# A change to a kernel

A Trainium2 kernel in Tile. Each change is traced through the code before it is run; then its result is given, and at the end why.

## The inputs

From the reference program:

~~~python
D_MODEL = 1024
BATCH = 1
SEQ = 256
DEPTH = 2
HEAD_DIM = 64
N_BRANCH = 4
BRANCH_WIDTH = D_MODEL // N_BRANCH
POOL_WINDOWS = (2, 4, 8, 16)
N_POOL_GROUPS = len(POOL_WINDOWS)
POOL_GROUP = BRANCH_WIDTH // N_POOL_GROUPS
CONV_K = 3
MOBA_HEADS = BRANCH_WIDTH // HEAD_DIM
MOBA_BLOCK = 256
MOBA_TOPK = 3
MOBA_Q_CHUNK = 64
FOX_HEADS = BRANCH_WIDTH // HEAD_DIM
FOX_Q_BLOCK = 128
D_FF = 4 * D_MODEL
ROPE_THETA = 500000.0
ROPE_DIM = HEAD_DIM // 4
ALPHA = (2 * DEPTH) ** 0.25
BETA = (8 * DEPTH) ** -0.25
LN_EPS = 1e-5
FORGET_BIAS_INIT = 2.0
IN_SPLIT_WIDTHS = (BRANCH_WIDTH,) * 10 + (FOX_HEADS, N_BRANCH * D_MODEL)
IN_WIDTH = 10 * BRANCH_WIDTH + FOX_HEADS + N_BRANCH * D_MODEL
FORGET_COL0 = 10 * BRANCH_WIDTH
RET_HEADS = 4
RET_DK = 256
RET_DV = 512
RET_CHUNK = 128
ROPE_BASE = 10000.0
GN_EPS = 1e-5
NSA_HEADS = 16
NSA_KV_GROUPS = 2
NSA_HD = 64
CMP_LEN = 32
CMP_STRIDE = 16
CMP_HIDDEN = 256
SEL_BLOCK = 64
SEL_TOPK = 8
WINDOW = 512
NSA_Q_BLOCK = 64
EPS = 1e-6
def setup_inputs(seed=0):
    out = dict(first_inputs(seed))
    for name, value in second_inputs(seed + 1).items():
        if name != "x":
            out[name + "_2"] = value
    return out
def setup_inputs(seed=0):
    import zlib
    import numpy as np
    out = dict(_drawn_inputs(seed))
    spreads = {}
    factors = {'pool_scale': 8.0,
     'b_up': 5.887,
     'norm_mix_g_2': 5.122,
     'cmp_pos_k_2': 8.0,
     'cmp_pos_v_2': 8.0,
     'norm_ffn_g_2': 5.249,
     'norm_final_g_2': 5.412}
    for name, (base, spread) in spreads.items():
        noise = np.random.default_rng([zlib.crc32(name.encode()), seed]).standard_normal(out[name].shape)
        drawn = base * np.exp(spread * noise) if base else spread * noise
        out[name] = __import__('jax').numpy.asarray(drawn.astype(out[name].dtype))
    for name, factor in factors.items():
        out[name] = (out[name] * factor).astype(out[name].dtype)
    return out
~~~

## The kernel

This version passes the check below. Parts that the changes do not touch are left out, as marked.

~~~python
import math
from contextlib import ExitStack
import numpy as np
import concourse.bacc as bacc
import concourse.bass as bass
import concourse.tile as tile
from concourse import bass_utils, mybir
F32 = mybir.dt.float32
F32R = mybir.dt.float32r
BF = mybir.dt.bfloat16
I32 = mybir.dt.int32
AF = mybir.ActivationFunctionType
ALU = mybir.AluOpType
AX = mybir.AxisListType
P = 128
T = 256
D = 1024
DEPTH = 2
ALPHA = (2 * DEPTH) ** 0.25
LN_EPS = 1e-5
RMS_EPS = 1e-6
# ... lines 22 to 26 left out
FFN_H = 2816
WCOLS = 2080
WBUFS = 8
RAWBUFS = 2
# ... lines 31 to 38 left out
W1, W2 = 19, 25
L_SCR = 384
EARLY = 2
TAIL_ENG = lambda v, g: g
# ... lines 43 to 48 stand in the diff
    large = 16 + (np.log(np.maximum(d, 1) / 16.0) / math.log(8.0) * 16).astype(np.int64)
    return np.where(d < 16, d, np.minimum(large, 31))
def host_consts():
    c = {n: np.zeros((P, w), np.float32) for n, w in CONST_SHAPES}
# ... lines 53 to 58 left out
    for h in range(RET_H):
        lg = math.log(1.0 - 2.0 ** (-5.0 - h))
# ... lines 61 to 65 left out
    for j in range(2):
        for half in range(2):
            w = (2, 4, 8, 16)[2 * j + half]
            c["rcnt"][half * 64:(half + 1) * 64, j * T:(j + 1) * T] = 1.0 / np.minimum(n + 1, w)
# ... lines 70 to 90 left out
def kernel_body(tc, I, out, consts, onehot, stop=99, dbg=None):
    nc = tc.nc
    V, S, G, PE = nc.vector, nc.scalar, nc.gpsimd, nc.tensor
    mm = PE.matmul
    ctx = ExitStack()
    with ctx:
        ctx.enter_context(tc.manual_schedule())
        cp = ctx.enter_context(tc.tile_pool(name="cp", bufs=1))
        wp = ctx.enter_context(tc.tile_pool(name="wp", bufs=RAWBUFS))
        up = ctx.enter_context(tc.tile_pool(name="up", bufs=1))
        cur = {}
        sm = ctx.enter_context(tc.tile_pool(name="sm", bufs=8))
        pm = ctx.enter_context(tc.tile_pool(name="pm", bufs=3, space=bass.MemoryType.PSUM))
        pa = ctx.enter_context(tc.tile_pool(name="pa", bufs=5, space=bass.MemoryType.PSUM))
        dr = ctx.enter_context(tc.tile_pool(name="dr", bufs=1, space=bass.MemoryType.DRAM))
        cnt = [0]
        ctab = {}
        def uid():
            cnt[0] += 1
            return cnt[0]
# ... lines 111 to 123 left out
        x = cp.tile([P, 2, D], F32, name="x")
# ... lines 125 to 130 left out
        def psum(pool, name="ps"):
            return pool.tile([P, 512], F32, tag="b", name=f"{name}{uid()}")
        def work(name="w", n=512, dt=F32, shape=None, tag="w", bufs=None):
            return cur["pool"].tile(shape or [P, n], dt, tag=tag, name=f"{name}{uid()}", bufs=bufs or cur.get(tag))
        def pair_tile(name, dt=F32):
            return work(name, dt=dt, shape=[P, 2, T])
        def small(n, tag=None):
            return sm.tile([P, n], F32, tag=tag or f"s{n}", name=f"sm{uid()}", bufs=2 if n > 8 else 8)
        def two(ap):
            return ap.rearrange("p (f t) -> p f t", f=2)
        def rows(ap, r0, nk):
            return ap[r0:r0 + nk * P].rearrange("(k p) c -> p k c", p=P)
# ... lines 143 to 146 left out
        state = {"ld": 0, "sp": 0, "raw": 0, "half": 0, "calm": False}
        ada = {"done": set()}
        class Item:
# ... lines 150 to 155 left out
                self.raw = wp.tile([P, WCOLS], F32, tag="raw", name=f"raw{uid()}")[:, :self.nk * self.nc]
# ... lines 157 to 162 left out
            def split(self, eng=None):
                hk = self.nk // 2
                i = self.halves
                h = wp.tile([P, WCOLS // 2], F32R, tag="wh", name=f"wh{uid()}", bufs=WBUFS)
                l_ = wp.tile([P, WCOLS // 2], F32R, tag="wl", name=f"wl{uid()}", bufs=WBUFS)
                hv = h[:, :hk * self.nc].rearrange("p (k c) -> p k c", k=hk)
                lv = l_[:, :hk * self.nc].rearrange("p (k c) -> p k c", k=hk)
                src = self.raw[:, i * hk:(i + 1) * hk, :]
                S.activation(hv, src, AF.Copy)
                (eng or V).tensor_tensor(lv, src, hv, ALU.subtract)
                self.w += [(hv[:, k, :], lv[:, k, :]) for k in range(hk)]
                self.halves += 1
            def free(self):
                state["half"] -= 2
        def add(run, parts=None, nk=8, nc_=256, quiet=False):
# ... lines 178 to 189 left out
        def top_up(i, must=False, eng=None, limit=99):
# ... lines 191 to 229 left out
        def side(gen, period=1, delay=1):
            s = [gen, delay, period]
            sides.append(s)
            return s
        def finish(s):
            if s in sides:
                sides.remove(s)
                for _ in s[0]:
                    pass
# ... lines 239 to 279 left out
        def rowsof(hi, lo):
            return [(hi[:, k, :], lo[:, k, :]) for k in range(hi.shape[1])]
        class KOuter:
# ... lines 283 to 290 left out
            def run(self, it, u):
# ... lines 292 to 303 left out
                if self.i == self.n:
                    top_up(it.index, True, TAIL_ENG(V, G), TAIL_LIMIT)
# ... lines 306 to 312 left out
        U = {}
        def new_u():
            U["h"] = up.tile([P, 8, T], F32R, tag="uh", name=f"uh{uid()}")
            U["l"] = up.tile([P, 8, T], F32R, tag="ul", name=f"ul{uid()}")
            U["u"] = rowsof(U["h"], U["l"])
# ... lines 318 to 323 left out
        def put_half(ps, t, hf, scale, shift, eng):
            uf = work("u")
            for j in range(4):
                f = hf * 4 + j
                o, i_ = uf[:, j * P:(j + 1) * P], ps[:, j * P:(j + 1) * P]
                if eng == "V":
                    V.tensor_scalar(o, i_, scale[:, f:f + 1], 0.0 if shift is None else shift[:, f:f + 1],
                                    op0=ALU.mult, op1=ALU.add)
                elif shift is None:
                    S.activation(o, i_, AF.Copy, scale=scale[:, f:f + 1])
                else:
                    S.activation(o, i_, AF.Identity, scale=scale[:, f:f + 1], bias=shift[:, f:f + 1])
            return uf
        def split_half(uf, t, hf, eng="S"):
            c = slice(t * P, (t + 1) * P)
            uv = uf.rearrange("p (k c) -> p k c", k=4)
            oh = U["h"][:, hf * 4:hf * 4 + 4, c]
            if eng == "S":
                S.activation(oh, uv, AF.Copy)
            else:
                (V if eng == "V" else G).tensor_copy(oh, uv)
            V.tensor_tensor(U["l"][:, hf * 4:hf * 4 + 4, c], uv, oh, ALU.subtract)
        def put_u(z, t, scale, shift):
            pss = [transposed(z, hf, pm) for hf in range(2)]
            ufs = [put_half(pss[hf], t, hf, scale, shift, "SV"[hf]) for hf in range(2)]
            for hf in range(2):
                split_half(ufs[hf], t, hf)
        def split(h, l_, src, scale=None):
            if scale is None:
                S.activation(h, src, AF.Copy)
                V.tensor_tensor(l_, src, h, ALU.subtract)
            else:
                S.activation(h, src, AF.Copy, scale=scale)
                V.scalar_tensor_tensor(l_, src, scale, h, op0=ALU.mult, op1=ALU.subtract)
        def power(dst, src, s1, op1, s2, op2):
            G.tensor_scalar(dst, src, s1, s2, op0=op1, op1=op2)
            G.tensor_tensor(dst, dst, nhalf[:, 0:dst.shape[1]], ALU.pow)
        def neg_mean(s2):
            m = small(1, "nmu")
            V.tensor_scalar(m, s2[:, 0:1], s2[:, 1:2], -1.0 / D, op0=ALU.add, op1=ALU.mult)
            return m
        def ln_rstd(xt, nmu):
            junk = work("junk", D, dt=BF)
            ss = small(1, "ss")
            S.activation(junk, xt, AF.Square, bias=nmu, accum_out=ss)
            r = small(1, "rstd")
            power(r, ss, 1.0 / D, ALU.mult, LN_EPS, ALU.add)
            return r
        def rms_rstd(xt):
            ss = small(2, "ss2")
            junk = work("junk", D, dt=BF)
            for hf in range(2):
                s_ = slice(hf * 512, (hf + 1) * 512)
                S.activation(junk[:, s_], xt[:, s_], AF.Square, accum_out=ss[:, hf:hf + 1])
            r = small(1, "rstd")
            power(r, ss[:, 0:1], ss[:, 1:2], ALU.add, D * RMS_EPS, ALU.add)
            return r
        def ztile():
            return work("z", D, tag="z")
        def ln_u(t, nmu, scale, shift):
            xt = x[:, t, :]
            r = ln_rstd(xt, nmu)
            yield 1
            z = ztile()
            for hf in range(2):
                s_ = slice(hf * 512, (hf + 1) * 512)
# ... lines 390 to 403 stand in the diff
                if c == "s":
                    if i is not None:
                        top_up(i, True, S_ENG(V, G), S_LIMIT)
                else:
                    next(chains[int(c)], None)
            U["rest"] = chains
        def finish_u(t):
            for _ in U["rest"][t]:
                pass
        def columns(pool, name, pieces, n, bufs=1):
# ... lines 414 to 423 left out
            c = pool.tile([P, n], F32, name=f"{name}{uid()}", tag=name, bufs=bufs)
# ... lines 425 to 428 left out
        def bias_inputs():
            oh = work("oh", 1024, tag="z")[0:32, :]
            G.dma_start(oh, onehot)
            tab = small(NH, "tab")[0:32, :]
            G.dma_start(tab, I["rel_bias_2"])
            return oh, tab
        def bias_scratch():
            oh, tab = bias_inputs()
# ... lines 437 to 443 left out
            mm(ps[0:NH, :], tab, oh[:, 512:1024], start=True, stop=True)
# ... lines 445 to 447 left out
        def proj(src, c0, evac, uu=None, c1=None, units=2, nrow=0):
            if c1 is None:
                parts = [rows(src[:, c0:c0 + 256], nrow, 8)]
            else:
                parts = [rows(src[:, c0:c0 + P], nrow, 8), rows(src[:, c1:c1 + P], nrow, 8)]
            def run(it):
                ps = psum(pm, "pj")
                for f in range(2):
                    stat(ps[:, f * T:(f + 1) * T], it.w, f, uu() if uu else U["u"])
                    if f == 0:
                        yield 1
                evac(ps)
                yield 1
            return add(run, parts)
        def proj_tokens(src, cols, evacs, first=False):
# ... lines 463 to 468 left out
            def run0(it):
                if first:
                    finish_u(0)
# ... lines 472 to 476 left out
            def run1(it):
                one(it, 1, 0)
                if first:
                    finish_u(1)
                    state["calm"] = False
# ... lines 482 to 491 left out
        def proj_early(srcs, evacs):
            its, tk = [], []
            def one(j, t):
                ps = psum(pm, "pv")
                mov(ps[:, :256], its[j].w, 0, 256, U["u"], t, late=t == 0 and j > 0)
                S.activation(tk[j][:, t * 256:(t + 1) * 256], ps[:, :256], AF.Copy)
            def run(it):
                it.hold = True
                its.append(it)
                j = len(its) - 1
                tk.append(work("tk"))
                if j == 0:
                    finish_u(0)
                one(j, 0)
                if j + 1 < len(srcs):
                    return
                finish_u(1)
                state["calm"] = False
                for j in range(len(srcs)):
                    one(j, 1)
                    its[j].free()
                    yield 2
                for j in range(len(srcs)):
                    ps = psum(pm, "pj")
                    for f in range(2):
                        for t in range(2):
                            PE.transpose(ps[:, f * T + t * P:f * T + (t + 1) * P],
                                         tk[j][:, t * 256 + f * P:t * 256 + (f + 1) * P], ident)
                    evacs[j](ps)
                    yield 1
            for src in srcs:
                add(run, [src], quiet=True)
# ... lines 524 to 647 left out
        def begin_all(it):
# ... lines 649 to 659 left out
                        w = wp.tile([P, WCOLS // 2], F32, tag=("wh", "wl")[j // 2 % 2], name=f"aw{uid()}", bufs=WBUFS)
# ... lines 661 to 702 left out
            for t in range(2):
                xt = x[:, t, :]
# ... lines 705 to 753 left out
        def block1_layer(l):
# ... lines 755 to 814 left out
            def qk(c0, b0, s, name, then=None):
                def ev(ps):
# ... lines 817 to 835 left out
            def attention(n, q_, k_, v_, fox):
# ... lines 837 to 847 left out
                def logits(h):
# ... lines 849 to 854 left out
                    for qt, (a, b_) in enumerate(SPAN):
                        V.tensor_tensor_reduce(L[:, a:b_], ps[:, a:b_], bias.pop((h, qt)), 1.0, 3e38, ALU.add, ALU.min,
                                               sm_[:, qt:qt + 1])
                        S.activation(L[:, a:b_], L[:, a:b_], AF.Exp, scale=-1.0, bias=sm_[:, qt:qt + 1],
                                     accum_out=sm_[:, 2 + qt:3 + qt])
# ... lines 860 to 918 left out
            def pool(pps):
                pls = []
                for f in range(2):
                    pp_ = pps[f]
                    s_prev, wd, sums = pp_, 1, {}
                    for w_ in (2, 4, 8, 16):
                        if w_ > (4, 16)[f]:
                            break
                        s_ = work("ps_")[:, :272]
# ... lines 928 to 933 left out
                    for half in range(2):
                        r = slice(half * 64, half * 64 + 64)
                        s_ = sums[(2, 4, 8, 16)[2 * f + half]]
# ... lines 937 to 950 left out
            def ev_keep(name, b):
                def ev(ps):
# ... lines 953 to 991 left out
            def gate_chunk(fp, n):
                def ev(ps):
# ... lines 994 to 1022 left out
            def w_out(fp):
                add(lambda it: ko.run(it, hid[fp]), [rows(I["w_o"][l], fp * 256, 2)], 2, D)
# ... lines 1025 to 1035 left out
            w_out(0)
# ... lines 1037 to 1046 left out
            for fp in (1, 2, 3):
                w_out(fp)
            def post(t, acc, gb, lg, lb):
                xt = x[:, t, :]
                y_ = ztile()
                hs = [slice(hf * 512, (hf + 1) * 512) for hf in range(2)]
                bs = small(12, "bst")
                for hf, s_ in enumerate(hs):
                    V.tensor_tensor(y_[:, s_], acc[hf], gb[:, s_], ALU.mult)
                    V.scalar_tensor_tensor(xt[:, s_], xt[:, s_], ALPHA, y_[:, s_], op0=ALU.mult, op1=ALU.add)
                    if t == 0 or hf:
                        V.bn_stats(bs[:, hf * 6:hf * 6 + 6], xt[:, s_])
                    yield 1
                if t:
                    V.bn_stats(bs[:, 0:6], xt[:, hs[0]])
                mv = small(2, "bmv")
                V.bn_aggr(mv, bs)
                r = small(1, "rstd")
                power(r, mv[:, 1:2], LN_EPS, ALU.add, 0.0, ALU.add)
                for s_ in hs:
                    V.scalar_tensor_tensor(y_[:, s_], xt[:, s_], mv[:, 0:1], lg[:, s_], op0=ALU.subtract, op1=ALU.mult)
                yield 1
                s2 = small(2, "sum2")
                for hf, s_ in enumerate(hs):
                    V.scalar_tensor_tensor(xt[:, s_], y_[:, s_], r, lb[:, s_], op0=ALU.mult, op1=ALU.add,
                                           accum_out=s2[:, hf:hf + 1])
                st["nmu", t] = neg_mean(s2)
            def chain_mid(t):
                yield from post(t, ko.acc[t], ada[l, 2], st["lg"], st["lb"])
                yield from ln_u(t, st["nmu", t], ada[l, 4], ada[l, 3])
            def mid(it):
                for i in (2, 4, 3):
                    need(l, i)
                junction([chain_mid(0), chain_mid(1)], ORDER_MID, it.index)
                if l + 1 < DEPTH:
                    st["prep"] = side(prep_block1(l + 1), 1, 8)
                else:
                    st["prep"] = side(prep_block2(0), 1, 8)
# ... lines 1085 to 1087 left out
            def up_ev(j):
                def ev(ps):
# ... lines 1090 to 1093 left out
                    hh, hl = pair_tile("hh", F32R), pair_tile("hl", F32R)
                    S.activation(hh, two(r), AF.Square)
                    G.tensor_tensor(r, r, r, ALU.mult)
                    V.tensor_tensor(hl, two(r), hh, ALU.subtract)
                    hdn[j] = rowsof(hh, hl)
                return ev
            def up_src(j):
                return I["w_up"][l][:, j * 256:(j + 1) * 256]
            def up_chunk(j):
                proj(I["w_up"][l], j * 256, up_ev(j))
            def down_chunk(j):
                add(lambda it: ko2.run(it, hdn[j]), [rows(I["w_down"][l], j * 256, 2)], 2, D)
            proj_early([rows(up_src(j), 0, 8) for j in range(EARLY)], [up_ev(j) for j in range(EARLY)])
            for j in range(EARLY - 2):
                down_chunk(j)
            for j in range(EARLY, 16):
# ... lines 1110 to 1112 left out
                down_chunk(j - 2)
            down_chunk(14)
            down_chunk(15)
            def chain_end(t):
                yield from post(t, ko2.acc[t], ada[l, 5], st["lg"], st["lb"])
# ... lines 1118 to 1124 stand in the diff
                if l + 1 < DEPTH:
                    need(l + 1, 1)
                    need(l + 1, 0)
                junction([chain_end(0), chain_end(1)], ORDER_MID, it.index)
            add(end, quiet=True)
        prep2 = {}
        def prep_block2(l):
            yield from columns(cp, "col2", [
                v128(I["norm_mix_g_2"][l]), v128(I["norm_ffn_g_2"][l]),
                I["cmp_pos_k_2"][l].rearrange("(i two) d -> i (two d)", two=2),
                I["cmp_pos_v_2"][l].rearrange("(i two) d -> i (two d)", two=2)], 48, bufs=2)
            prep2[l] = ctab["col2"]
# ... lines 1137 to 1145 stand in the diff
            cur.clear()
            cur.update(pool=b2, w=W2, z=2, L2=3)
            load_consts(b2, 2)
            NB = B2["NB"] = b2.tile([P, NH, T], F32, name="NB")
            B2["NC"] = b2.tile([P, 2, NH, NCMP], F32, name="NC")
            nc.sync.dma_start(NB, bass.AP(tensor=scr.tensor, offset=scr.offset + 127, ap=[[L_SCR - 1, P], [P * L_SCR, NH], [1, T]]))
            side(cmp_bias(), 1, 6)
        def cmp_bias():
            oh, tab = bias_inputs()
# ... lines 1155 to 1158 left out
            for qt in range(2):
                ps = psum(pa, "nc")
                for n in range(NCMP):
                    o = qt * P - 16 * n - 31 + 255
                    mm(ps[:, n * NH:(n + 1) * NH], oh[:, o:o + P], tab, start=True, stop=True)
# ... lines 1164 to 1166 left out
        def block2_layer(l):
            wi = I["w_in_2"][l]
            st = {}
            vr, qn, gs, y_ret, yT, oT, rq = {}, {}, {}, {}, {}, {}, {}
            def begin(it):
                st["col"] = prep2[l]
                if l + 1 < DEPTH:
                    side(prep_block2(l + 1), 1, 40)
# ... lines 1175 to 1177 left out
            def ret_v(h, first=False):
                def ev(j):
                    def f(t, ps):
                        if (h, t) not in vr:
                            vr[h, t] = work("vr")
                        S.activation(vr[h, t][:, j * 256:(j + 1) * 256], ps, AF.Copy)
                    return f
                c0 = 2048 + h * 512
                proj_tokens(wi, ((c0, c0 + 256), (c0 + 256, c0 + 512)), (ev(0), ev(1)), first=first)
            ret_v(0, True)
            def ev_q(j):
                def ev(ps):
                    qn[j] = pair_tile("qn")
                    V.tensor_scalar(qn[j], two(ps), -0.125, None, op0=ALU.mult)
                return ev
            for j in range(4):
                proj(wi, 6144 + j * 256, ev_q(j))
            def ev_c(ps):
                X, Y = st["X"], st["Y"] = pair_tile("X"), pair_tile("Y")
# ... lines 1197 to 1200 left out
                st["kcbd"] = b2.tile([P, 2, 30], F32, name=f"kcbd{l}", tag="kcbd")
                G.memset(st["kcbd"], 0.0)
                st["vcbd"] = []
                for nm in "kv":
# ... lines 1205 to 1210 stand in the diff
                ksw = st["ksw"] = [pair_tile("ksw") for g in range(2)]
                for g in range(2):
                    r, o = slice(g * 64, g * 64 + 64), slice(64 - g * 64, 128 - g * 64)
                    V.tensor_copy(ksw[g][r], ps[r])
                    nc.scalar.dma_start(ksw[g][o], ksw[g][r])
            proj(wi, 7424, ev_k, c1=7680)
            def vs_chunk(j):
                def run(it):
# ... lines 1219 to 1222 left out
                    if j == 1:
                        vsw = st["vsw"] = pair_tile("vsw")
                        sg = st["sg"] = B2["pool"].tile([P, 2, NH, 3], F32, name=f"sg{l}", tag="sg")
                        for t in range(2):
                            S.activation(vsw[:, t, :], st["pv"][t][:, :256], AF.Copy)
                            gv = sg[:, t].rearrange("p h b -> p (h b)")
                            S.activation(gv, st["pv"][t][:, 256:304], AF.Tanh, scale=0.5)
                            V.tensor_scalar(gv, gv, 0.5, 0.5, op0=ALU.mult, op1=ALU.add)
                    yield 1
                add(run, [rows(wi[:, a:b], j * 512, 4) for a, b in ((7552, 7680), (7808, 7936), (7936, 7984))], 4, 304)
            vs_chunk(0)
            vs_chunk(1)
            def flat(kv):
                X, Y = st["X"], st["Y"]
                fl = work("fl", 480).rearrange("p (i g n) -> p i g n", i=16, g=2)
                for g in range(2):
                    for par in range(2):
                        src = (X if par == g else Y)[par * 64:par * 64 + 64, kv, :]
                        r = slice(par * 64, par * 64 + 64)
                        sv = bass.AP(tensor=src.tensor, offset=src.offset + par, ap=[src.ap[0], [2, 16], [16, NCMP]])
                        V.tensor_tensor(fl[r, :, g, :], sv,
                                        st["col"][r, 16 + kv * 16:32 + kv * 16].unsqueeze(2).to_broadcast([64, 16, NCMP]), ALU.add)
                fs = work("fs", dt=F32R, shape=[P, 16, 60], tag="z")
                flv = fl.rearrange("p i g n -> p i (g n)")
# ... lines 1247 to 1257 stand in the diff
                        for a in range(2):
                            mm(ps[0:60, 0:256], fs[:, j * 8 + k, :], it.w[k][a],
                               start=j == 0 and a == 0 and k == 0, stop=j == 1 and a == 1 and k == 7)
# ... lines 1261 to 1267 stand in the diff
            def cmp_tail(kv, hs):
                ps = psum(pa, "hidT")
                for f in range(2):
                    mm(ps[:, f * 30:(f + 1) * 30], hs[:, f * P:(f + 1) * P], C("comb")[0:60, :], start=True, stop=True)
                hx = small(60, "hx")
                V.tensor_copy(hx, ps[:, 0:60])
                h2 = small(60, "h2")
                V.tensor_tensor(h2, hx, hx, ALU.mult)
                V.tensor_scalar(h2, h2, 0.044715, 1.0, op0=ALU.mult, op1=ALU.add)
                V.tensor_tensor(h2, h2, hx, ALU.mult)
                S.activation(h2, h2, AF.Tanh, scale=math.sqrt(2.0 / math.pi))
                hg = small(60, "hg")
                V.scalar_tensor_tensor(hg, h2, 1.0, hx, op0=ALU.add, op1=ALU.mult)
                w2 = st["w2" + "kv"[kv]]
                if kv == 1:
                    hr = work("hr", 480).rearrange("p (k g h n) -> p k g h n", k=2, g=2, h=8)
                    for k in range(2):
                        for g in range(2):
# ... lines 1286 to 1291 stand in the diff
                        mm(ps[:, 0:30], w2[:, k].rearrange("p a b -> p (a b)"), hg[:, k * 30:(k + 1) * 30], start=k == 0, stop=k == 1)
                    for b in range(2):
                        r = slice(b * 64, b * 64 + 64)
                        V.tensor_scalar(st["kcbd"][r, :, b * NCMP:(b + 1) * NCMP], ps[r, 0:30].rearrange("p (g n) -> p g n", g=2),
                                        0.5, None, op0=ALU.mult)
                else:
                    for g in range(2):
                        for k in range(2):
                            mm(ps[0:120, g * 64:(g + 1) * 64], hr[:, k, g].rearrange("p h n -> p (h n)"), w2[:, k, 0, :],
                               start=k == 0, stop=k == 1)
                    bdm = C("bdm")[0:120, :].unsqueeze(2).to_broadcast([120, 8, 64])
                    for g in range(2):
                        st["vcbd"].append(work("vcbd"))
                        V.tensor_tensor(st["vcbd"][g][0:120].rearrange("p (h d) -> p h d", h=8),
                                        ps[0:120, g * 64:(g + 1) * 64].unsqueeze(1).to_broadcast([120, 8, 64]), bdm, ALU.mult)
                yield 1
            for kv in range(2):
                for j in range(2):
                    cmp_chunk(kv, j)
            def cmp_attention():
                PTc = st["PTc"] = work("PTc")
                Lcs = []
                for qt in range(2):
# ... lines 1315 to 1320 left out
                    mn = small(16, "cmn")
                    V.tensor_reduce(mn, Lc, axis=AX.X, op=ALU.min)
                    V.tensor_tensor(Lc, Lc, mn.unsqueeze(2).to_broadcast([P, NH, NCMP]), ALU.subtract)
                    S.activation(Lc, Lc, AF.Exp, scale=-1.0)
                    Lcs.append(Lc)
                    yield 1
                for qt, Lc in enumerate(Lcs):
                    V.tensor_tensor(Lc, Lc, C("cmask", qt * NCMP, (qt + 1) * NCMP).unsqueeze(1).to_broadcast([P, NH, NCMP]), ALU.mult)
                    sm_ = small(16, "csm")
                    V.tensor_reduce(sm_, Lc, axis=AX.X, op=ALU.add)
                    V.tensor_scalar(sm_, sm_, 1e-30, None, op0=ALU.max)
                    V.reciprocal(sm_, sm_)
# ... lines 1333 to 1338 stand in the diff
                    for g in range(2):
                        PE.transpose(ptc[0:120, g * T + qt * P:g * T + (qt + 1) * P], lv[:, g * 120:(g + 1) * 120], ident)
                V.tensor_copy(PTc[0:120], ptc[0:120, :])
                yield 1
            def logits(h):
                a, b, g = h // 2, h % 2, h // 8
                r = slice(b * 64, b * 64 + 64)
                L = work("L2", shape=[P, 2, 384], tag="L2")
                sm_ = small(8, "nst")
                for qt in range(2):
# ... lines 1349 to 1354 left out
                    for br in range(2):
                        i_ = qt * 2 + br
                        V.tensor_tensor_reduce(lv[:, br], pv[:, br], bias, 1.0, 3e38, ALU.add, ALU.min, sm_[:, i_:i_ + 1])
                        S.activation(lv[:, br], lv[:, br], AF.Exp, scale=-1.0, bias=sm_[:, i_:i_ + 1],
                                     accum_out=sm_[:, 4 + i_:5 + i_])
                return L, sm_
            def normalise(h, L, sm_):
                rs = small(4, "nrs")
# ... lines 1363 to 1369 left out
            def weights_t(L):
                res = []
                for br in range(2):
# ... lines 1373 to 1376 left out
                    if br:
                        S.activation(PT[:, :384], pt[:, :384], AF.Copy)
                    else:
                        V.tensor_copy(PT[:, :384], pt[:, :384])
                    res.append(PT)
                return res
            def values(a, PTs):
# ... lines 1384 to 1387 left out
                for br in range(2):
                    c0 = br * P + g * 64
                    for j, (c, o) in enumerate(((slice(0, T), slice(0, T)), (slice(T, T + P), slice(P, T)))):
                        for b in range(2):
# ... lines 1392 to 1399 stand in the diff
                yield from cmp_attention()
                pend = {}
                PTs = {}
                for h in range(NH + 4):
# ... lines 1404 to 1408 left out
                    if 0 <= h - 2 < NH:
                        PTs[h - 2] = weights_t(pend.pop(h - 2)[0])
                    yield 1
                    if 0 <= h - 3 < NH and (h - 3) % 2:
                        a = (h - 3) // 2
                        values(a, [PTs.pop(2 * a), PTs.pop(2 * a + 1)])
                        yield 1
            def ev_rot(h, nm):
                def ev(ps):
                    if (h, nm) == (0, "k"):
                        st["heads"] = side(heads())
                    ps = two(ps)
                    a_, b_, r_ = pair_tile("ra"), pair_tile("rb"), pair_tile("rr")
# ... lines 1422 to 1426 left out
                    if nm == "q":
                        st["ret", h] = side(ret_scores(h), 1, 3)
                return ev
            def ret_scores(h):
                k_, q_ = rq.pop((h, "k")), rq.pop((h, "q"))
# ... lines 1432 to 1441 left out
            def ret_gate(h):
                def ev(j):
                    def f(t, ps):
# ... lines 1445 to 1447 left out
                        S.activation(gv, ps, AF.Tanh, scale=0.5)
                        V.scalar_tensor_tensor(gv, gv, 1.0, ps, op0=ALU.add, op1=ALU.mult)
                        if (j, t) == (1, 1):
                            finish(st["ret", h])
                            st["reto", h] = side(ret_out(h))
                    return f
                c0 = 4096 + h * 512
                proj_tokens(wi, ((c0, c0 + 256), (c0 + 256, c0 + 512)), (ev(0), ev(1)))
            def ret_out(h):
                yh, yl = ([pair_tile(n_, F32R) for _ in range(2)] for n_ in ("yh", "yl"))
                sT = st.pop(("sT", h))
                ys = []
                for t in range(2):
# ... lines 1461 to 1466 left out
                    bs = small(6, "gst")
                    V.bn_stats(bs, ps)
                    mv = small(2, "bmv")
                    V.bn_aggr(mv, bs)
                    rs = small(1, "grs")
                    power(rs, mv[:, 1:2], GN_EPS, ALU.add, 0.0, ALU.add)
                    y_ = gs.pop((h, t))
                    V.scalar_tensor_tensor(y_, ps, mv[:, 0:1], y_, op0=ALU.subtract, op1=ALU.mult)
                    ys.append((y_, rs))
# ... lines 1476 to 1479 left out
                for t, (y_, rs) in enumerate(ys):
# ... lines 1481 to 1483 left out
                    for j in range(2):
                        split(yh[j][:, :, t * P:(t + 1) * P], yl[j][:, :, t * P:(t + 1) * P],
                              pt[:, j * T:(j + 1) * T].rearrange("p (k c) -> p k c", k=2))
                    yield 1
                yT[h] = rowsof(yh[0], yl[0]) + rowsof(yh[1], yl[1])
            def ret_proj(h):
                def chunk_(cc):
                    def run(it):
                        finish(st["reto", h])
                        for fp in range(2):
                            ps = psum(pm, "yr")
                            for f in range(2):
                                stat(ps[:, f * T:(f + 1) * T], it.w, 2 * fp + f, yT[h])
                            j = 2 * cc + fp
                            if h == 0:
                                y_ret[j] = pair_tile("yret")
                                S.activation(y_ret[j], two(ps), AF.Copy)
# ... lines 1501 to 1503 left out
                    add(run, [rows(I["w_o_ret_2"][l][:, cc * 512:(cc + 1) * 512], h * 512, 4)], 4, 512)
                chunk_(0)
                chunk_(1)
            for h in range(RET_H):
                if h:
                    ret_v(h)
                proj(wi, 1024 + h * 256, ev_rot(h, "k"))
                proj(wi, h * 256, ev_rot(h, "q"))
# ... lines 1512 to 1515 left out
            ta, tb, hid, on = {}, {}, {}, []
            def gate_a(fp):
                def ev(ps):
                    ta[fp] = pair_tile("ta")
                    S.activation(ta[fp], two(ps), AF.Tanh, scale=0.5)
                proj(wi, 7984 + fp * 256, ev)
            def gate_b(fp):
                def ev(ps):
                    tb[fp] = pair_tile("tb")
                    S.activation(tb[fp], two(ps), AF.Tanh, scale=0.5)
                proj(wi, 9008 + fp * 256, ev)
            def weigh_ret(fp):
                V.scalar_tensor_tensor(ta[fp], ta[fp], 1.0, y_ret[fp], op0=ALU.add, op1=ALU.mult)
            def nsa_out(fp):
                def ev(ps):
                    V.scalar_tensor_tensor(tb[fp], tb[fp], 1.0, two(ps), op0=ALU.add, op1=ALU.mult)
                    V.tensor_tensor(tb[fp], tb[fp], ta[fp], ALU.add)
                    hh, hl = pair_tile("hh", F32R), pair_tile("hl", F32R)
                    split(hh, hl, tb[fp], 0.5)
                    hid[fp] = rowsof(hh, hl)
                def src():
# ... lines 1537 to 1545 stand in the diff
                add(lambda it: ko.run(it, hid[fp]), [rows(I["w_out_2"][l], fp * 256, 2)], 2, D)
            def weigh(fps):
                def run(it):
                    for fp in fps:
                        weigh_ret(fp)
# ... lines 1551 to 1554 left out
            for fp in range(1, 4):
                gate_a(fp)
                gate_b(fp)
            weigh(range(4))
            nsa_out(0)
# ... lines 1560 to 1569 stand in the diff
                    V.tensor_tensor(x[:, t, s_], x[:, t, s_], acc[hf], ALU.add)
            def chain_mid(t):
# ... lines 1572 to 1605 stand in the diff
                if l + 1 < DEPTH:
# ... lines 1607 to 1622 stand in the diff
            add(end, quiet=True)
        U["rest"] = ((), ())
        add(begin_all, quiet=True)
        for l in range(DEPTH):
            if stop > l:
                block1_layer(l)
        if stop > 2:
            add(enter_block2)
            for l in range(DEPTH):
# ... lines 1632 to 1638 stand in the diff
    "x", "c", "positions", "w_ada", "b_ada", "w_in", "b_in", "w_pool", "pool_scale", "conv_w", "w_branch", "w_o",
    "ln1_g", "ln1_b", "w_up", "b_up", "w_down", "ln2_g", "ln2_b", "norm_mix_g_2", "w_in_2", "cmp_pos_k_2",
    "cmp_pos_v_2", "cmp_w1_k_2", "cmp_w2_k_2", "cmp_w1_v_2", "cmp_w2_v_2", "w_o_ret_2", "w_o_nsa_2", "w_out_2",
    "norm_ffn_g_2", "w_ffn_in_2", "w_ffn_out_2", "rel_bias_2", "norm_final_g_2",
)
def program(shapes, stop=99):
    nc = bacc.Bacc("TRN2", target_bir_lowering=False, num_devices=1)
    I = {}
    for i, n in enumerate(NAMES):
        shape, dt = shapes[n]
        I[n] = nc.dram_tensor(f"in_{n}_dram", shape, mybir.dt.from_np(np.dtype(dt)), kind="ExternalInput").ap()
    table, onehot = host_consts()
    consts = nc.dram_tensor("const_dram", table.shape, F32, kind="ExternalInput").ap()
    oh = nc.dram_tensor("onehot_dram", onehot.shape, F32, kind="ExternalInput").ap()
    out = nc.dram_tensor("out_0_dram", (1, T, D), F32, kind="ExternalOutput").ap()
    with tile.TileContext(nc) as tc:
        kernel_body(tc, I, out, consts, oh, stop=stop)
# ... lines 1656 to 1664 left out
~~~

## The check

Each version is built for the chip and then run in the instruction-level simulator with its race detector on. The run must end, and the outputs must be finite and agree with the reference within bounds. A version can fail by a data race, a semaphore race, a deadlock, NaN or inf, wrong values, a read of memory that it has not written, or a refusal by the build. The simulator fills memory that was never written with NaN and refuses most reads of bytes that still belong to an earlier tile. Tile gives a tile its slot at its first write; tiles of one tag take their slots in the order in which the code first writes them, while other ready work may be reordered; a deadlock over slots is found when the kernel is built.

## Change 1, to the kernel above

~~~diff
--- before.py
+++ after.py
@@ -43,6 +43,7 @@
 TAIL_LIMIT = 0
 S_ENG = lambda v, g: g
 S_LIMIT = 2
+ORDER_RMS = "000s111"
 ORDER_MID = "000010s01111"
 def t5_bucket(dist):
     d = np.maximum(dist, 0)
@@ -390,14 +391,19 @@
                 V.tensor_scalar(z[:, s_], xt[:, s_], nmu, r, op0=ALU.add, op1=ALU.mult)
             yield 1
             put_u(z, t, scale, shift)
-        def rms_u(t, gain):
+        def rms_u(t, gain, lent=False):
             xt = x[:, t, :]
             r = rms_rstd(xt)
             yield 1
-            z = ztile()
-            V.tensor_scalar(z, xt, r, math.sqrt(D), op0=ALU.mult, op1=ALU.mult)
+            lent = lent and t == 1
+            z = wp.tile([P, WCOLS // 2], F32, tag="wh", name=f"zl{uid()}", bufs=WBUFS)[:, :D] if lent else ztile()
+            state["half"] += lent
+            for hf in range(2):
+                s_ = slice(hf * 512, (hf + 1) * 512)
+                V.tensor_scalar(z[:, s_], xt[:, s_], r, math.sqrt(D), op0=ALU.mult, op1=ALU.mult)
             yield 1
             put_u(z, t, gain, None)
+            state["half"] -= lent
         def junction(chains, order, i=None):
             new_u()
             for c in order:
@@ -1118,7 +1124,7 @@
                 if l + 1 < DEPTH:
                     yield from ln_u(t, st["nmu", t], ada[l + 1, 1], ada[l + 1, 0])
                 elif stop > 2:
-                    yield from rms_u(t, prep2[0][:, 0:8])
+                    yield from rms_u(t, prep2[0][:, 0:8], lent=True)
             def end(it):
                 finish(st["prep"])
                 need(l, 5)
@@ -1137,9 +1143,7 @@
             yield 1
         B2 = {}
         def enter_block2(it):
-            if stop > 1:
-                for t in range(2):
-                    finish_u(t)
+            finish_u(0)
             b1x.close()
             b2 = ctx.enter_context(tc.tile_pool(name="b2", bufs=1))
             B2["pool"] = b2
@@ -1205,6 +1209,7 @@
                     w2 = st["w2" + nm] = b2.tile([P, 2, 2, 64], F32, name=f"w2{nm}{l}", tag=f"w2{nm}")
                     for dup in range(2):
                         nc.sync.dma_start(w2[:, :, dup, :], I[f"cmp_w2_{nm}_2"][l].rearrange("(k p) c -> p k c", p=P))
+                st["flat"] = side(flats(), 1, 3)
             proj(wi, 7168, ev_c)
             def ev_k(ps):
                 ps = two(ps)
@@ -1247,11 +1252,15 @@
                 S.activation(fs[:, :, 0:30], flv, AF.Copy)
                 V.tensor_tensor(fs[:, :, 30:60], flv, fs[:, :, 0:30], ALU.subtract)
                 return fs
+            def flats():
+                st["fs"] = []
+                for kv in range(2):
+                    st["fs"].append(flat(kv))
+                    yield 1
             def cmp_chunk(kv, j):
                 def run(it):
                     if j == 0:
-                        if kv == 0:
-                            st["fs"] = [flat(0), flat(1)]
+                        finish(st["flat"])
                         st["hid"] = psum(pa, "hid")
                     ps, fs = st["hid"], st["fs"][kv]
                     for k in range(8):
@@ -1261,7 +1270,7 @@
                     if j == 1:
                         hs = work("hs")[0:60, 0:256]
                         V.tensor_copy(hs, ps[0:60, 0:256])
-                        s_ = side(cmp_tail(kv, hs))
+                        s_ = side(cmp_tail(kv, hs), 1, 2)
                         st["cmp", kv] = s_
                     yield 1
                 add(run, [rows(I[f"cmp_w1_{'kv'[kv]}_2"][l], j * D, 8)])
@@ -1286,6 +1295,7 @@
                             V.tensor_copy(hr[:, k, g], hg[:, k * 30 + g * NCMP:k * 30 + (g + 1) * NCMP]
                                           .unsqueeze(1).to_broadcast([P, 8, NCMP]))
                 yield 1
+                yield 1
                 ps = psum(pa, "cmp")
                 if kv == 0:
                     for k in range(2):
@@ -1333,6 +1343,7 @@
                     V.tensor_tensor(sm_, sm_, st["sg"][:, qt, :, 0], ALU.mult)
                     V.tensor_tensor(Lc, Lc, sm_.unsqueeze(2).to_broadcast([P, NH, NCMP]), ALU.mult)
                     yield 1
+                yield 1
                 ptc = psum(pa, "ptc")
                 for qt, Lc in enumerate(Lcs):
                     lv = Lc.rearrange("p h n -> p (h n)")
@@ -1392,8 +1403,9 @@
                             mm(op[b * 64:b * 64 + 64, o], st["vsw"][:, j, c0:c0 + 64], PTs[b][br][:, c],
                                start=False, stop=br == 1 and j == 1)
                 if a % 2 == 0:
-                    oT[a // 2] = pair_tile("oT")
-                S.activation(oT[a // 2][:, a % 2, :], op[:, :T], AF.Copy)
+                    oT[a // 2] = pair_tile("oh", F32R), pair_tile("ol", F32R)
+                oh, ol = oT[a // 2]
+                split(oh[:, a % 2, :], ol[:, a % 2, :], op[:, :T])
             def heads():
                 finish(st["cmp", 0])
                 finish(st["cmp", 1])
@@ -1537,9 +1549,7 @@
                     if not on:
                         finish(st["heads"])
                         for j in range(4):
-                            oh, ol = pair_tile("oh", F32R), pair_tile("ol", F32R)
-                            split(oh, ol, oT.pop(j))
-                            on.extend(rowsof(oh, ol))
+                            on.extend(rowsof(*oT.pop(j)))
                     return on
                 proj(I["w_o_nsa_2"][l], fp * 256, ev, uu=src)
             def w_out(fp):
@@ -1560,10 +1570,9 @@
             nsa_out(1)
             w_out(0)
             nsa_out(2)
-            w_out(1)
             nsa_out(3)
-            w_out(2)
-            w_out(3)
+            for fp in (1, 2, 3):
+                w_out(fp)
             def add_x(t, acc):
                 for hf in range(2):
                     s_ = slice(hf * 512, (hf + 1) * 512)
@@ -1572,34 +1581,38 @@
                 add_x(t, ko.acc[t])
                 yield from rms_u(t, st["col"][:, 8:16])
             def mid(it):
-                junction([chain_mid(0), chain_mid(1)], "01010101")
-                finish_u(0)
-                finish_u(1)
+                junction([chain_mid(0), chain_mid(1)], ORDER_RMS, it.index)
             add(mid, quiet=True)
             nf = FFN_H // 256
             ko2 = KOuter(nf)
             hdn, sl = {}, {}
-            def chunk_a(j):
+            def ev_a(j):
                 def ev(ps):
                     s_ = sl[j] = work("s")
                     S.activation(s_, ps, AF.Tanh, scale=0.5)
                     V.scalar_tensor_tensor(s_, s_, 1.0, ps, op0=ALU.add, op1=ALU.mult)
-                proj(I["w_ffn_in_2"][l], j * 256, ev)
-            def chunk_b(j):
+                return ev
+            def ev_b(j):
                 def ev(ps):
                     s_ = sl.pop(j)
                     V.tensor_tensor(s_, s_, ps, ALU.mult)
                     hh, hl = pair_tile("hh", F32R), pair_tile("hl", F32R)
                     split(hh, hl, two(s_), 0.5)
                     hdn[j] = rowsof(hh, hl)
-                proj(I["w_ffn_in_2"][l], FFN_H + j * 256, ev)
+                return ev
+            def chunk_a(j):
+                proj(I["w_ffn_in_2"][l], j * 256, ev_a(j))
+            def chunk_b(j):
+                proj(I["w_ffn_in_2"][l], FFN_H + j * 256, ev_b(j))
             def down_chunk(j):
                 add(lambda it: ko2.run(it, hdn[j]), [rows(I["w_ffn_out_2"][l], j * 256, 2)], 2, D)
-            for j in range(nf):
+            proj_early([rows(I["w_ffn_in_2"][l][:, c:c + 256], 0, 8) for c in (0, FFN_H)], [ev_a(0), ev_b(0)])
+            for j in range(1, nf):
                 chunk_a(j)
                 chunk_b(j)
-                if j:
-                    down_chunk(j - 1)
+                if j > 1:
+                    down_chunk(j - 2)
+            down_chunk(nf - 2)
             down_chunk(nf - 1)
             def chain_end(t):
                 add_x(t, ko2.acc[t])
@@ -1607,16 +1620,22 @@
                     yield from rms_u(t, prep2[l + 1][:, 0:8])
                 elif stop > 4:
                     xt = x[:, t, :]
-                    r = rms_rstd(xt)
-                    yield 1
-                    z = ztile()
-                    V.tensor_scalar(z, xt, r, math.sqrt(D), op0=ALU.mult, op1=ALU.mult)
-                    V.tensor_tensor(xt, z, st["gf"], ALU.mult)
+                    ss = small(2, "ss2")
+                    junk = work("junk", D, dt=BF)
+                    hs = [slice(hf * 512, (hf + 1) * 512) for hf in range(2)]
+                    for hf, s_ in enumerate(hs):
+                        S.activation(junk[:, s_], xt[:, s_], AF.Square, scale=1.0 / math.sqrt(D), accum_out=ss[:, hf:hf + 1])
+                    r = small(1, "rstd")
+                    power(r, ss[:, 0:1], ss[:, 1:2], ALU.add, RMS_EPS, ALU.add)
+                    yield 1
+                    for hf, s_ in enumerate(hs):
+                        V.scalar_tensor_tensor(xt[:, s_], xt[:, s_], r, st["gf"][:, s_], op0=ALU.mult, op1=ALU.mult)
+                        (nc.sync, nc.scalar)[hf].dma_start(out[0, t * P:(t + 1) * P, s_], xt[:, s_])
             def end(it):
                 if l + 1 == DEPTH and stop > 4:
                     st["gf"] = ztile()
                     nc.sync.dma_start(st["gf"], across(I["norm_final_g_2"], D))
-                junction([chain_end(0), chain_end(1)], "01010101")
+                junction([chain_end(0), chain_end(1)], ORDER_RMS if l + 1 < DEPTH else "0011", it.index if l + 1 < DEPTH else None)
                 if l + 1 == DEPTH:
                     finish_u(0)
                     finish_u(1)
@@ -1632,7 +1651,8 @@
                 if stop > 2 + l:
                     block2_layer(l)
         go()
-        nc.sync.dma_start(out[0].rearrange("(t p) d -> p t d", p=P), x)
+        if stop < 5:
+            nc.sync.dma_start(out[0].rearrange("(t p) d -> p t d", p=P), x)
         if stop <= 2:
             b1x.close()
 NAMES = (
~~~

### Trace

1. Hunks in order.
- `ORDER_RMS` is a new string.
- `rms_u` gains `lent`: z may come from wp tag "wh", `state["half"]` moves by one, and the scaling runs in halves.
- The last block-1 `chain_end` passes `lent=True`.
- `enter_block2` keeps only `finish_u(0)`.
- `ev_c` starts a side `flats()`, which builds `st["fs"]` (tag "z"). `cmp_chunk` finishes that side.
- `cmp_tail` gets delay 2 and one more yield. `cmp_attention` gets one more yield.
- `values` writes `oh`/`ol` F32R directly (tag "w"), and `nsa_out` only lists them.
- `w_out(1)` moves after `nsa_out(3)`.
- `mid` uses `ORDER_RMS`. The FFN starts with `proj_early`, and down chunks lag by two.
- The final norm scales inside the square and stores x itself in four DMAs. The old store runs only for `stop < 5`.

2. Does a block-1 tile outlive `b1x.close()`? The last `chain_end` steps are: hf 0, hf 1, `y_`, then sums and `rms_rstd`, then z, then `put_u`. That makes six. `ORDER_MID` "000010s01111" has six 0s and five 1s. Chain 0 therefore runs all of `put_u(0)`, and chain 1 stops after its z.
At `enter_block2` only `put_u(1)` is open. It needs z, `prep2[0]`, `U` and `uf`. z for t == 1 is in wp, `prep2[0]` comes from `columns(cp, ...)`, U is in up, and `work("u")` is called after `cur.update(pool=b2, ...)`. `junk` was last written in step 4 of the chain, and `r` is read only in step 5. Nothing in the closed pool is touched afterwards.

3. Who runs `put_u(1)`, and before which reader? `ret_v(0, True)` goes to `proj_tokens(first=True)`. Its `run0` calls `finish_u(0)`, and its `run1` calls `one(it, 1, 0)` and then `finish_u(1)`. By analogy of names, `one(it, 1, 0)` is the second item on t = 0, and t = 1 follows `finish_u(1)`. The body of `one` is left out. The q projections, which read both halves, are added after it. The order closes for the printed lines.

4. Does the lent slot fit? The "wh" tile is `WCOLS // 2` = 1040 columns and z takes 1024. An F32 tile in that tag is already used by `aw`. Could it be a ninth "wh" tile whose predecessors all wait for U at t = 1? The chain-1 allocation comes after the `s`, so halves split there count. `state["half"] += lent` makes later `top_up` calls see it, but the test at the moment of lending would lie in `top_up`, whose lines are left out.
What is printed: `TAIL_LIMIT = 0` stops the top-up at the last down chunk, and `S_LIMIT = 2` bounds the one at `s`. The last down chunk's own halves are consumed before the junction. No printed line shows eight outstanding halves, and none excludes them. This stays a possible slot deadlock, unproven.

5. `flats()`: do both z slots (z=2) get stuck? `fs` is 16 x 60 = 960 columns, two tiles, held from shortly after `ev_c` until their `cmp_chunk`s. The other z user in reach is `cmp_bias`, whose `oh` is requested with delay 6 after entry. The four q projections alone give eight yields before `ev_c`. Its matmuls also precede the cmp matmuls on the PE. `finish(st["flat"])` precedes every read of `st["fs"]`. For kv = 1 the side is already out of `sides`, so the call is harmless. `st["col"]` is set in `begin`, before.

6. `cmp_tail`: tail 0 and tail 1 may now overlap. `hx`, `h2` and `hg` have n = 60 > 8, hence bufs=2, one for each. `heads` finishes both tails before `cmp_attention` reads `kcbd` and `values` reads `vcbd`. The extra yield before `ptc` splits no accumulation group.

7. `values`: `split(oh[:, a % 2, :], ol[:, a % 2, :], op[:, :T])`. ScalarE reads PSUM, then VectorE computes `op - h` with one PSUM input and one SBUF input. The Trainium skill's PSUM page allows one PSUM tensor input per VectorE instruction, so this is legal. The same page makes two engines on one bank a collision, but VectorE needs `h` from ScalarE, so the two reads are ordered. `rowsof(*oT.pop(j))` gives the same rows as before.

8. Does tag "w" (W2 = 25) still suffice? Near the end of `heads` the new form holds eight tiles where the old held four. Also alive are qn 4, ksw 2, vsw 1, vcbd 2, PTc 1 and, from h = 0 on, y_ret 4: 22 in all. The retention tiles (vr, gs, sT, rotations, yh/yl) and PT come on top.
Does the peak coincide? The last `oh`/`ol` pair opens at a = 6, that is at h - 3 = 13, late in twenty iterations. PTc and vcbd stay needed only until the last `values`, qn until the last logits at about h = 15. So at a = 6 qn is nearly spent. How far retention has advanced depends on the pacing in `go`, which is left out. At a = 4 the count, with all ten residents taken as still held, is 6 + 10 + 4 = 20, leaving five. This is tight and a second possible deadlock, but the printed lines do not place the retention peaks there.
After `heads`: on 8, ta 4, tb 4, hid 2 give 18. At `nsa_out(3)`: 8 + 2 + 6 to 8 give at most 18. That part fits.

9. `mid` with "000s111": a chain has three steps (add_x with rstd, z, `put_u`), so both finish inside the junction and every later reader of U sees both halves. `proj_early` calls `finish_u` on exhausted chains.
`proj_early` runs `evacs[0]` before `evacs[1]`, so `sl[0]` exists when `ev_b(0)` pops it. It transposes `tk[j][:, t*256 + f*128]` to `f*T + t*P`, which is the layout of `proj`.

10. Down chunks: nf = 11. j = 2 gives down 0, j = 6 gives down 4, j = 10 gives down 8, then 9 and 10 follow. That is eleven runs for `KOuter(nf)`, each after its `ev_b`. Three live `hdn` pairs take six tiles.

11. Final norm: `scale=1.0 / math.sqrt(D)` under Square gives the sum over x²/D. `power` adds the two halves and `RMS_EPS`, and the exponent from `nhalf` gives the rstd. `sqrt(D)` is no longer needed, and the values agree. "0011" covers the two steps of each chain. The four stores cover t = 0, 1 and columns 0–511 and 512–1023 once each, each after its VectorE write. At `stop=99` the old store is skipped, so no output byte has two writers.

12. Weighing: no wrong value, race or illegal operand appears. The open points are slot budgets in steps 4 and 8, both deadlocks found at build, neither shown. The riskiest new access is the read of z by `put_u(1)` after `b1x.close()`. The line that closes it takes z from `wp` when `lent` is true. A pass is expected, with deadlock as the main alternative.

Verdict before the run: it passes the check (chance of passing: 68 in 100).

### Result

The version deadlocked.

~~~text
DeadlockException: Deadlock detected!
Tile raw1853_11751 (needed by I-11752, InstDMACopy from kernel.py::162) is waiting for a slot of tag 'raw' of pool 'wp' (bufs=2); all of that tag's slots are held by raw1813_11513, raw1835_11652.
Tile rr1834_11647 (needed by I-11650, InstTensorTensor from kernel.py::1436) is waiting for a slot of tag 'w' of pool 'b2' (bufs=25); all of that tag's slots are held by PT1816_11526, PT1818_11532, PTc1590_10264, ksw1525_9944, oh1724_11039, oh1821_11570, ol1725_11040, ol1822_11571, qn1500_9710, qn1507_9773, ra1832_11645, rb1833_11646, vcbd1588_10260, vcbd1589_10262, vr1791_11407, vr1812_11511, vsw1540_10031, yh1742_11146, yh1743_11147, yl1744_11148, yl1745_11149, yret1753_11189, yret1765_11245, yret1775_11299, yret1781_11351.
Tile pt1857_11766 (needed by I-11767, InstMatmult from kernel.py::1386) is waiting for a slot of tag 'b' of pool 'pa' (bufs=5); all of that tag's slots are held by pt1837_11661, pt1839_11667, pt1855_11760, qk1848_11708, qk1849_11714.
If the tiles on a line above must be live at the same time, raise bufs= for their tag or give some of them another tag.
  line 1679, in kernel: nc, table, onehot = program({n: (a.shape, a.dtype) for n, a in arrays.items()})
  line 1674, in program: with tile.TileContext(nc) as tc:
~~~

## Trying a fix

Step 8 of the trace names this shortage of tag 'w', though it fears it at a = 6. The message shows it at the second pair: `oh1724`, `ol1725`, `oh1821` and `ol1822` fill four of the 25 slots in `b2`, and `rr1834` finds none. A repair can take these early pairs out of tag 'w'.

~~~diff
--- before.py
+++ after.py
@@ -1404,5 +1404,9 @@
                                start=False, stop=br == 1 and j == 1)
                 if a % 2 == 0:
-                    oT[a // 2] = pair_tile("oh", F32R), pair_tile("ol", F32R)
+                    if a < 4:
+                        oz = work("oz", dt=F32R, shape=[P, 4, T], tag="z")
+                        oT[a // 2] = oz[:, 0:2, :], oz[:, 2:4, :]
+                    else:
+                        oT[a // 2] = pair_tile("oh", F32R), pair_tile("ol", F32R)
                 oh, ol = oT[a // 2]
                 split(oh[:, a % 2, :], ol[:, a % 2, :], op[:, :T])
~~~

A `z` slot has 1024 columns, so it holds one `oh`/`ol` pair. Two pairs use the two slots that `fs` has left, and tag 'w' keeps at most four output tiles, as many as the old `oT`. No space is added. The next printed user of `z`, `mid`, comes after the last `nsa_out`. The risk is a left-out user of `z` between the heads and `nsa_out(3)`, or a retention peak moved by the new delays. Chance of passing: 66 in 100.

The patched version passed the check.

The run confirms that tag `w` falls short once the second `oh`/`ol` pair opens, and that two pairs fit in `z`. It does not show how many slots stay free; the patched version was not run on a chip. The patch cures the fault and undoes no part of the change. It gives up the `z` slots until `nsa_out(3)` has read them, so another `z` tile would wait. Taking the early pairs out of tag `w` is not the only possible repair. Keeping each `oT` entry as one F32 tile in `w`, split after the heads, would also spare the two extra slots at `a = 2`, but it takes back the change to `values`. It was not run on this version.

## Why change 1 failed

By the check's rule for tiles of one tag, first writes follow code order, so a tile without a slot also holds back those behind it. The rotated tile `rr1834`, made in `ev_rot` by a retention projection, stands in front of the next head's transposed weights (PTs). The PTs that hold slots, likely head 6's, would be freed by `values(3)`, but that call also needs head 7's, which are first written after the waiting tile. Their PSUM sources, likely, keep the `pa` slots, and the weight load likely stalls behind this.

Before the change `values` opened one F32 tile for each `oT` entry, and the F32R pairs were made in `nsa_out` only after `finish(st["heads"])`, when the logits and PTs no longer needed slots.

On a chip. The build stops while the instructions are being ordered, so no program exists and nothing reaches a chip.

The trace in hindsight. Step 8 suspected the right tag but weighed only `a = 6` and `a = 4` ("20, leaving five") and closed on "the printed lines do not place the retention peaks there". The retention tiles it listed and the PTs were never counted, and `a = 2` was not tried.

By the step's own residents, `a = 2` gives 4 oh/ol + 10 + 4 yret = 18, leaving seven. With the residents that the message still shows (qn 2 and ksw 1 in place of 4 and 2) the 18 becomes 15, leaving ten. The rotation needs three, yh/yl four, vr two and one head's PTs two: eleven, one too many. The change had added two tiles at that point.

The step also never asked which tile queues behind which.

Step 4's suspicion, the lent `wh` slot, is not borne out: the message names tiles waiting only for tags `raw`, `w` and `b`, and the patched version passes with the lent slot in place.

To carry over. When a change lengthens or doubles a tile's life in a tag shared by interleaved streams, side generators or projections, add every other stream's tiles at each early and middle trip, not only the last, and check whether the tiles that would free slots are first written after the one that waits.
